# A change to a kernel

A Trainium2 kernel in Tile. Each change is traced through the code before it is run; then its result is given, and at the end why.

## The inputs

From the reference program:

~~~python
D_MODEL = 1024
BATCH = 1
SEQ = 1024
DEPTH = 2
N_EVEN = (DEPTH + 1) // 2
N_ODD = DEPTH // 2
HG_HEADS = 4
HG_DK = 128
HG_DV = 128
HG_WIDTH = HG_HEADS * HG_DK
HG_CHUNK = 32
CV_CH = D_MODEL - HG_HEADS * HG_DV
CV_K = 31
IN_COLS = 4 * HG_WIDTH + 2 * CV_CH
POOL_WINDOWS = (2, 4, 8, 16)
POOL_GROUPS = len(POOL_WINDOWS)
POOL_CH = D_MODEL // POOL_GROUPS
MEM_LEN = 256
XA_HEADS = 4
XA_DH = D_MODEL // XA_HEADS
D_FF = -(-(8 * D_MODEL) // (3 * 256)) * 256
ALPHA = (2 * DEPTH) ** 0.25
BETA = (8 * DEPTH) ** -0.25
LN_EPS = 1e-5
RMS_EPS = 1e-6
kernel_name = "hgrn2_conformer_pool_hybrid_deepnorm"
_drawn_inputs = setup_inputs
def setup_inputs(seed: int = 0) -> dict:
    key = jax.random.key(seed)
    ks = jax.random.split(key, 32)
    f32 = jnp.float32
    nrm = lambda k, shape, scale: jax.random.normal(k, shape, f32) * scale
    gain = lambda k, shape: 1.0 + 0.02 * jax.random.normal(k, shape, f32)
    bias = lambda k, shape: 0.02 * jax.random.normal(k, shape, f32)
    d = D_MODEL
    return {
        "x": jax.random.normal(ks[0], (BATCH, SEQ, d), f32),
        "mem": jax.random.normal(ks[1], (BATCH, MEM_LEN, d), f32),
        "lb_param": nrm(ks[2], (DEPTH + 1, HG_WIDTH), 0.1),
        "mem_ln_g": gain(ks[3], (d,)),
        "mem_ln_b": bias(ks[4], (d,)),
        "ab_w_in": nrm(ks[5], (N_EVEN, d, IN_COLS), d ** -0.5),
        "hg_norm_g": gain(ks[6], (N_EVEN, HG_HEADS * HG_DV)),
        "cv_w": nrm(ks[7], (N_EVEN, CV_K, 1, CV_CH), CV_K ** -0.5),
        "cv_b": bias(ks[8], (N_EVEN, CV_CH)),
        "cv_ln_g": gain(ks[9], (N_EVEN, CV_CH)),
        "cv_ln_b": bias(ks[10], (N_EVEN, CV_CH)),
        "ab_w_out": nrm(ks[11], (N_EVEN, d, d), BETA * d ** -0.5),
        "pool_w": nrm(ks[12], (N_ODD, POOL_GROUPS, POOL_CH, POOL_CH), BETA * POOL_CH ** -0.5),
        "pool_scale": gain(ks[13], (N_ODD, d)),
        "ln_mix_g": gain(ks[14], (DEPTH, d)),
        "ln_mix_b": bias(ks[15], (DEPTH, d)),
        "xa_wq": nrm(ks[16], (DEPTH, d, d), d ** -0.5),
        "xa_wk": nrm(ks[17], (DEPTH, d, d), d ** -0.5),
        "xa_wv": nrm(ks[18], (DEPTH, d, d), d ** -0.5),
        "xa_wo": nrm(ks[19], (DEPTH, d, d), BETA * d ** -0.5),
        "ln_xa_g": gain(ks[20], (DEPTH, d)),
        "ln_xa_b": bias(ks[21], (DEPTH, d)),
        "ffn_wg": nrm(ks[22], (DEPTH, d, D_FF), d ** -0.5),
        "ffn_wu": nrm(ks[23], (DEPTH, d, D_FF), d ** -0.5),
        "ffn_wd": nrm(ks[24], (DEPTH, D_FF, d), BETA * D_FF ** -0.5),
        "ln_ffn_g": gain(ks[25], (DEPTH, d)),
        "ln_ffn_b": bias(ks[26], (DEPTH, d)),
    }
def setup_inputs(seed=0):
    import zlib
    import numpy as np
    out = dict(_drawn_inputs(seed))
    spreads = {}
    factors = {'lb_param': 6.198,
     'mem_ln_g': 8.0,
     'mem_ln_b': 5.569,
     'hg_norm_g': 8.0,
     'cv_b': 8.0,
     'cv_ln_g': 8.0,
     'cv_ln_b': 8.0,
     'pool_scale': 8.0}
    for name, (base, spread) in spreads.items():
        noise = np.random.default_rng([zlib.crc32(name.encode()), seed]).standard_normal(out[name].shape)
        drawn = base * np.exp(spread * noise) if base else spread * noise
        out[name] = __import__('jax').numpy.asarray(drawn.astype(out[name].dtype))
    for name, factor in factors.items():
        out[name] = (out[name] * factor).astype(out[name].dtype)
    return out
~~~

## The kernel

This version passes the check below. Parts that the changes do not touch are left out, as marked.

~~~python
from contextlib import ExitStack
import concourse.bass as bass
import concourse.tile as tile
from concourse import mybir
from concourse._compat import with_exitstack
F32 = mybir.dt.float32
F32R = mybir.dt.float32r
BF16 = mybir.dt.bfloat16
U32 = mybir.dt.uint32
AF = mybir.ActivationFunctionType
ALU = mybir.AluOpType
AX = mybir.AxisListType
P = 128
S = 1024
D = 1024
DC = D // P
NT = S // P
FF = 2816
NFF = FF // P
HF = NFF // 2
MEM = 256
HEADS = 4
CH = 32
CVK = 31
DEPTH = 2
ALPHA = (2 * DEPTH) ** 0.25
LN_EPS = 1e-5
RMS_EPS = 1e-6
SM_SCALE = (D // HEADS) ** -0.5
POOL_WINDOWS = (2, 4, 8, 16)
ORDER_A = (1, 2, 5, 6, 3, 7, 4)
ORDER_D = (1, 5, 6, 3, 7, 4, 2)
ORDER_P = (1, 2, 6, 5, 7, 3, 4)
CHAIN = {1: 1, 6: 1, 7: 1, 4: 1, 5: 5, 3: 5, 2: 2}
ENDS = (4, 3, 2)
DOWN_A = {1: 0, 2: 1, 4: 2, 5: 3, 6: 4, 7: 5, 3: 6}
DOWN_B = {1: (0, 0), 5: (0, 1), 6: (1, 1), 4: (1, 0)}
AFFINE = {(1, 2): ((0, "vector"), (4, "gpsimd")), (1, 3): ((1, "vector"),), (1, 4): ((2, "vector"), (5, "gpsimd")),
          (1, 5): ((3, "vector"),), (5, 1): ((6, "gpsimd"),), (5, 3): ((7, "vector"),)}
C_LB = 0
C_HG = C_LB + 12
C_CVW = C_HG + 4
C_CVB = C_CVW + 4 * CVK
C_CLG = C_CVB + 4
C_CLB = C_CLG + 4
C_XG = C_CLB + 4
C_XB = C_XG + 8 * DEPTH
C_END = C_XB + 8 * DEPTH
K_ID = 0
K_CAUSAL = K_ID + P
K_CHUNK = K_CAUSAL + P
K_PREV = K_CHUNK + 4
K_BAND = K_PREV + 4 * 16
K_END = K_BAND + 4 * 2 * P
class Weights:
    def __init__(self, k):
        self.k = k
        self.items = []
        self.pos = self.loaded = self.split = 0
        self.split_ahead = 1
        self.lo_engine = ("vector",)
    def add(self, src, shape, scale=None, raw=False, page=False):
        self.items.append(dict(src=src, shape=shape, scale=scale, keep=raw or page, page=page))
    def load(self, parts=None):
        k, it = self.k, self.items[self.loaded]
        if it["page"]:
            it["raw"] = k.page(f"wp{self.loaded}", it["shape"])
        else:
            it["raw"] = k.raw.tile([P] + it["shape"], F32, tag="raw", name=f"raw{self.loaded}")
        if parts is None:
            k.nc.sync.dma_start(it["raw"], it["src"])
        else:
            for c in parts:
                k.nc.sync.dma_start(it["raw"][:, c, :], it["src"][:, c, :])
        self.loaded += 1
        return it["raw"]
    def parts(self):
        k, it, n = self.k, self.items[self.split], self.split
        it.pop("raw")
        it["hi"] = k.page(f"wh{n}", it["shape"], F32R)
        it["lo"] = k.page(f"wl{n}", it["shape"], F32R)
        self.split += 1
        return it["hi"], it["lo"]
    def split_next(self):
        k, it, n = self.k, self.items[self.split], self.split
        if it["keep"]:
            self.split += 1
            return
        raw = it.pop("raw")
        if it["scale"] is not None:
            r4 = raw.rearrange("p (g u) c -> p g u c", u=2)
            k.nc.vector.tensor_tensor(r4, r4, it["scale"](), op=ALU.mult)
        hi = k.page(f"wh{n}", it["shape"], F32R)
        lo = k.page(f"wl{n}", it["shape"], F32R)
        k.nc.scalar.copy(hi, raw)
        eng = getattr(k.nc, self.lo_engine[n % len(self.lo_engine)])
        eng.tensor_tensor(lo, raw, hi.bitcast(F32), op=ALU.subtract)
        it["hi"], it["lo"] = hi, lo
        self.split += 1
    def ahead(self, n_split, n_dma):
        while self.split < min(len(self.items), self.pos + n_split):
            if self.loaded <= self.split:
                self.load()
            self.split_next()
        while self.loaded < min(len(self.items), self.pos + n_dma):
            self.load()
    def take(self):
        self.ahead(1, 1)
        it = self.items[self.pos]
        self.pos += 1
        self.ahead(self.split_ahead, self.split_ahead + 3)
        return it.pop("raw") if it["keep"] else (it.pop("hi"), it.pop("lo"))
class Kern:
    def __init__(self, ctx, tc, a):
        self.tc, self.nc, self.a = tc, tc.nc, a
        nc = self.nc
        self.pool = ctx.enter_context(tc.tile_pool(name="pages", bufs=a["n_pages"]))
        self.raw = ctx.enter_context(tc.tile_pool(name="rawp", bufs=4))
        dram = ctx.enter_context(tc.tile_pool(name="dram", bufs=1, space=bass.MemoryType.DRAM))
        self.xD = [dram.tile([P, D], F32, name=f"xD{t}") for t in range(NT)]
        self.hD = [dram.tile([7, P, min(2, HF - c), 512], F32, name=f"hD{c}") for c in range(0, HF, 2)]
        self.memT = [dram.tile([P, 4, MEM], F32, name=f"memT{q}") for q in range(2)]
        self.tmp = ctx.enter_context(tc.tile_pool(name="tmp", bufs=4))
        self.small = ctx.enter_context(tc.tile_pool(name="small", bufs=16))
        self.cst = ctx.enter_context(tc.tile_pool(name="cst", bufs=1))
        self.psum = ctx.enter_context(tc.tile_pool(name="psum", bufs=8, space=bass.MemoryType.PSUM))
        self.n = 0
        self.w = Weights(self)
        self.bg = []
        self.bg2 = []
        self.bg3 = []
        self.credit = [0.0, 0.0]
        self.later = []
        self.AT = [None, None]
    def page(self, name, shape, dt=F32):
        self.n += 1
        return self.pool.tile([P] + shape, dt, tag="pg", name=f"{name}_{self.n}")
    def t2(self, name, shape, dt=F32, tag="t2", bufs=4):
        self.n += 1
        return self.tmp.tile([P] + shape, dt, tag=tag, bufs=bufs, name=f"{name}_{self.n}")
    def sm(self, name, n):
        self.n += 1
        return self.small.tile([P, n], F32, tag="sm", name=f"{name}_{self.n}")
    def ps(self, name, shape=(512,)):
        self.n += 1
        return self.psum.tile([P] + list(shape), F32, tag="ps", name=f"{name}_{self.n}")
    @staticmethod
    def _step(q, n):
        while q and n > 0:
            try:
                next(q[0])
                n -= 1
            except StopIteration:
                q.pop(0)
    def pump(self, n=1, n2=1):
        self._step(self.bg3, 1)
        for i, (q, c) in enumerate(((self.bg, n), (self.bg2, n2))):
            self.credit[i] += c
            k = int(self.credit[i])
            self.credit[i] -= k
            self._step(q, k)
    def drain(self):
        while self.bg or self.bg2:
            self.pump()
    def mm3(self, out, lh, ll, rh, rl, start, stop, more=False):
        mm = self.nc.tensor.matmul
        mm(out, ll, rh, start=start, stop=False, skip_group_check=more)
        mm(out, lh, rl, start=False, stop=False, skip_group_check=more)
        mm(out, lh, rh, start=False, stop=stop, skip_group_check=more)
    def split(self, hi, lo, src, lo_engine="vector"):
        self.nc.scalar.copy(hi, src)
        getattr(self.nc, lo_engine).tensor_tensor(lo, src, hi.bitcast(F32), op=ALU.subtract)
    def ln_params(self, g, b, n=D):
        nc = self.nc
        gt, bt = self.page("lng", [n]), self.page("lnb", [n])
        nc.sync.dma_start(gt, g.unsqueeze(0).broadcast_to([P, n]))
        nc.sync.dma_start(bt, b.unsqueeze(0).broadcast_to([P, n]))
        return gt, bt
    def rstd(self, out, var, eps):
        nc = self.nc
        nc.gpsimd.tensor_scalar(out, var, 1.0, eps, op0=ALU.mult, op1=ALU.add)
        nc.gpsimd.tensor_tensor(out, out, self.mhalf, op=ALU.pow)
    def ln_stats(self, parts, eps=LN_EPS):
        nc = self.nc
        st = self.sm("st", 6 * len(parts))
        mv = self.sm("mv", 3)
        for i, p in enumerate(parts):
            nc.vector.bn_stats(st[:, 6 * i:6 * i + 6], p)
        nc.vector.bn_aggr(mv[:, 0:2], st.rearrange("p (a b) -> p a b", b=6))
        self.rstd(mv[:, 2:3], mv[:, 1:2], eps)
        return mv
    def add_res(self, x, ps, eh, first=True, acc=None):
        sl = x[:, eh * 512:eh * 512 + 512]
        acc = None if acc is None else acc[:, eh:eh + 1]
        if first or acc is not None:
            self.nc.vector.scalar_tensor_tensor(sl, sl, ALPHA if first else 1.0, ps, op0=ALU.mult, op1=ALU.add, accum_out=acc)
        else:
            self.nc.vector.tensor_tensor(sl, sl, ps, op=ALU.add)
    def ln_a(self, x, st):
        nc = self.nc
        nc.vector.tensor_scalar(st[:, 2:3], st[:, 0:1], st[:, 1:2], -1.0 / D, op0=ALU.add, op1=ALU.mult)
        nc.scalar.activation(self.sq, x, AF.Square, bias=st[:, 2:3], accum_out=st[:, 3:4])
        nc.gpsimd.tensor_scalar(st[:, 3:4], st[:, 3:4], 1.0 / D, LN_EPS, op0=ALU.mult, op1=ALU.add)
        nc.gpsimd.tensor_tensor(st[:, 4:5], st[:, 3:4], self.mhalf, op=ALU.pow)
    def ln_b(self, x, st, gb):
        nc = self.nc
        nc.vector.scalar_tensor_tensor(x, x, st[:, 2:3], gb[0], op0=ALU.add, op1=ALU.mult)
        nc.vector.scalar_tensor_tensor(x, x, st[:, 4:5], gb[1], op0=ALU.mult, op1=ALU.add)
    def ln_n(self, x, st):
        nc = self.nc
        nc.gpsimd.tensor_tensor(st[:, 5:6], st[:, 2:3], st[:, 4:5], op=ALU.mult)
        nc.scalar.activation(x, x, AF.Identity, bias=st[:, 5:6], scale=st[:, 4:5])
    def transpose(self, out, x):
        self.nc.tensor.transpose(out, x, self.ident)
    def consts(self):
        nc, a = self.nc, self.a
        self.par = self.cst.tile([P, C_END], F32, name="par")
        nc.sync.dma_start(self.par, a["par"])
        self.kc = self.cst.tile([P, K_BAND], F32, name="kc")
        nc.sync.dma_start(self.kc, a["consts"][:, 0:K_BAND])
        self.ident = self.kc[:, K_ID:K_ID + P]
        self.causal = self.kc[:, K_CAUSAL:K_CAUSAL + P].bitcast(U32)
        self.prev = self.kc[:, K_PREV:K_PREV + 64].rearrange("p (a b) -> p a b", b=16)
        self.chmask = self.kc[:, K_CHUNK:K_CHUNK + 4]
        self.mhalf_t = self.cst.tile([P, 1], F32, name="mhalf_t")
        nc.gpsimd.memset(self.mhalf_t, -0.5)
        self.mhalf = self.mhalf_t[:, 0:1]
        self.sq = self.cst.tile([P, D], BF16, name="sq")
    def lower_bound(self):
        nc = self.nc
        lbp = self.par[:, C_LB:C_LB + 12]
        lbt = self.cst.tile([P, 32], F32, name="lbt")
# ... lines 233 to 236 left out
        for r in range(3):
            nc.vector.tensor_tensor(e[:, 4 * r:4 * r + 4], lbp[:, 4 * r:4 * r + 4], m, op=ALU.subtract)
        nc.scalar.activation(e, e, AF.Exp)
        nc.vector.tensor_tensor(s, e[:, 0:4], e[:, 4:8], op=ALU.add)
# ... lines 241 to 244 left out
    def load_xT(self):
        self.XH, self.XL = [[], []], [[], []]
        w = self.w
        dma = self.nc.sync.dma_start
        raws = [[self.page("xraw", [2, 512]) for _ in range(4)] for _ in range(2)]
        cuts = (slice(0, 1), slice(1, 2), slice(2, DC))
        r0 = w.load(cuts[:1])
        dma(raws[0][0][:, 0, :], self.a["xT"][0, 0, :, 0, :])
        for c in cuts[1:]:
            dma(r0[:, c, :], w.items[0]["src"][:, c, :])
        dma(raws[0][0][:, 1, :], self.a["xT"][0, 0, :, 1, :])
        for dp in range(1, 4):
# ... lines 257 to 261 left out
        for h in range(2):
            for dp, raw in enumerate(raws[h]):
                hi, lo = self.page("xh", [2, 512], F32R), self.page("xl", [2, 512], F32R)
                if h == 0 and dp == 0:
                    wh, wl = w.parts()
                    self.split(wh[:, cuts[0], :], wl[:, cuts[0], :], r0[:, cuts[0], :])
                    self.split(hi[:, 0, :], lo[:, 0, :], raw[:, 0, :])
                    for c in cuts[1:]:
                        self.split(wh[:, c, :], wl[:, c, :], r0[:, c, :])
                    self.split(hi[:, 1, :], lo[:, 1, :], raw[:, 1, :])
                else:
                    self.split(hi, lo, raw)
                self.XH[h].append(hi)
                self.XL[h].append(lo)
            if h == 0:
                w.split_next()
    def xT_of(self, h, kc):
        return self.XH[h][kc // 2][:, kc % 2, :], self.XL[h][kc // 2][:, kc % 2, :]
    def proj(self, banks, halves=(0, 1), pump=(1.3, 0.6), w=None, ahead=False):
        wh, wl = w or self.w.take()
        for kc in range(DC):
            for h in halves:
                xh, xl = self.xT_of(h, kc)
                self.mm3(banks[h], wh[:, kc, :], wl[:, kc, :], xh, xl, kc == 0, kc == DC - 1)
            self.pump(*pump)
            if ahead and kc in (2, 5):
                self.w.ahead(2 + (kc == 5), 4)
    def conv_taps(self, g, u):
        nc = self.nc
        acc = self.cacc[g] = self.page("cacc", [S])
        w = self.par[:, C_CVW + g * CVK:C_CVW + (g + 1) * CVK]
        nc.vector.tensor_scalar(acc, u, w[:, CVK - 1:CVK], self.par[:, C_CVB + g:C_CVB + g + 1],
                                op0=ALU.mult, op1=ALU.add)
        yield
        for s in range(1, CVK):
            j = CVK - 1 - s
            nc.vector.scalar_tensor_tensor(acc[:, s:], u[:, :S - s], w[:, j:j + 1], acc[:, s:],
                                           op0=ALU.mult, op1=ALU.add)
            yield
    def y_page(self, i, k, c):
        if (i, k, c // 2) not in self.Y:
            self.Y[i, k, c // 2] = self.page("y", [2, 512])
        return self.Y[i, k, c // 2][:, c % 2, :]
    def conv_norm(self):
        nc = self.nc
        live = {}
        for t in range(NT + 2):
            if t < NT:
# ... lines 310 to 314 left out
                yield
                nc.vector.tensor_scalar(live[t], pt, mv[:, 0:1], mv[:, 2:3], op0=ALU.subtract, op1=ALU.mult)
            yield
            if t >= 2:
# ... lines 319 to 348 left out
        nc.scalar.activation(kt, b, AF.Exp, scale=-1.0)
# ... lines 350 to 358 left out
    def hgrn_core(self, h, qt, kt, ke, dec, vf, sg):
# ... lines 360 to 377 left out
        def stage_b(t):
            vk, vm, sc = live[t]
            pd = self.ps("hgd")
            nc.tensor.matmul(pd, vk[:, P:2 * P], vm.rearrange("p a b -> p (a b)"), start=True, stop=True)
            for c in range(4):
                n = 4 * t + c
                if n == S // CH - 1:
                    break
                new = self.ssp.tile([P, P], F32, tag="st", name=f"state{h}_{n}")
                nc.vector.scalar_tensor_tensor(new, sst[n], dec[:, n:n + 1], pd[:, c * P:(c + 1) * P],
                                               op0=ALU.mult, op1=ALU.add)
                sst.append(new)
# ... lines 390 to 403 left out
        def stage_d(t):
            on, po, ss = live[(t, "o")]
            nc.scalar.activation(on, po[:, 0:P], AF.Copy, scale=ss[:, 1:2])
        def stage_e(t):
            on = live.pop((t, "o"))[0]
            i, j = divmod(t, 4)
            if j == 0:
                oT[i] = self.ps("hgt")
            self.transpose(oT[i][:, j * P:(j + 1) * P], on)
            if j == 3:
                sl = slice(i * 512, i * 512 + 512)
                nc.vector.scalar_tensor_tensor(self.y_page(i, 0, h), oT[i], self.par[:, C_HG + h:C_HG + h + 1], sg[:, sl],
                                               op0=ALU.mult, op1=ALU.mult)
                self.y_ready[i] += 1
# ... lines 418 to 432 left out
    def mixer0(self):
# ... lines 434 to 437 left out
        self.ssp = self.ctx0.enter_context(self.tc.tile_pool(name="ssp", bufs=10))
        self.smb = []
        for i in range(3):
            self.smb.append(self.ssp.tile([P, P], F32, tag=f"sc{i}", bufs=1, name=f"sc{i}"))
            nc.gpsimd.memset(self.smb[i], 0.0)
        self.szero = self.ssp.tile([P, P], F32, tag="sz", bufs=1, name="szero")
        nc.gpsimd.memset(self.szero, 0.0)
        self.rmask = self.ssp.tile([P, S], BF16, tag="rm", bufs=1, name="rmask")
# ... lines 446 to 493 left out
    def out_operands(self):
        A, B = {}, {}
        for k in (1, 2):
            B[k] = [self.w.take() for _ in range(2)]
        while self.y_ready[0] < 4:
            self.pump()
        A[1] = [self.Y[0, 0, g] for g in range(2)]
        self.sides = A, B
        self.src = self.operands7(ORDER_A, lambda j, g: A[j][g], lambda j, g: B[j][g], 2)
        self.made = [next(self.src) for _ in range(2)]
    def mixer0_out(self):
# ... lines 505 to 508 left out
        A, B = self.sides
        take2 = lambda: [self.w.take() for _ in range(2)]
        Y = lambda i, k: [self.Y[i, k, g] for g in range(2)]
        def load(t):
            x[t] = self.page("x", [D])
            nc.sync.dma_start(x[t], self.a["x"][t * P:(t + 1) * P, :])
        def add(j, p, b):
            self.add_block(j, b, x[p], x[p + 4], sts[p], sts[p + 4])
            if j == 3:
                self.ln_a(x[p], sts[p])
            if j == 4:
                self.w.ahead(4 + (p + 1) // 2, 7)
                self.ln_a(x[p + 4], sts[p + 4])
                if p > 1:
                    self.ln_b(x[p + 2], sts[p + 2], gb)
        def hook(j, g):
            if j == 1:
                if g == 0:
# ... lines 527 to 557 left out
        self.last = [lambda t=t: self.ln_b(x[t], sts[t], gb) for t in (6, 7)]
# ... lines 559 to 574 left out
        for _ in range(14):
# ... lines 576 to 587 left out
    def mem_load(self):
        self.M = [self.w.take() for _ in range(2)]
# ... lines 590 to 602 left out
    def mem_k(self):
        self.KH, self.KL = [], []
        self.mem_load()
        yield from self.mem_proj(self.KH, self.KL)
    def mem_v(self, load):
        self.VH, self.VL = [], []
        if load:
            self.mem_load()
        yield from self.mem_proj(self.VH, self.VL)
        self.M = None
# ... lines 613 to 633 left out
    def combos_B(self, B, step, eng):
# ... lines 635 to 647 left out
        else:
            for g in range(2):
                tt(B[2][g], B[2][g], B[6][g], op=ALU.subtract)
            B[4] = B[2]
    def down_B(self, eng):
        tt, take = eng.tensor_tensor, self.w.take
        T, T3, B22, B21 = {}, {}, {}, {}
        def get(j, g):
            if j == 1:
                r = T[g] = take()
            elif j == 5:
                T3[g], r = take(), T[g]
                tt(r, T3[g], r, op=ALU.subtract)
            elif j == 7:
                r = T3.pop(g)
                tt(r, B22.pop(g), r, op=ALU.subtract)
            elif j == 6:
                B22[g], r = take(), T[g]
                tt(r, B22[g], r, op=ALU.subtract)
            elif j == 4:
                B21[g], r = take(), T.pop(g)
                tt(r, B21[g], r, op=ALU.subtract)
            elif j == 3:
                r = B22[g]
            else:
                r = B21.pop(g)
            return r
        return get
    def operands7(self, order, fa, fb, ng, fast=()):
        for j in order:
            for g in range(ng):
                r = []
                for f, eng in ((fa, "vector" if (j, g) in fast else "gpsimd"), (fb, "vector")):
                    src = f(j, g)
                    hi, lo = self.page("dh", list(src.shape[1:]), F32R), self.page("dl", list(src.shape[1:]), F32R)
                    self.split(hi, lo, src, eng)
                    r += [hi, lo]
                yield r
    def seven(self, order, made, src, ng, nc, look, add, hook, outer):
        left = 7 * ng
        def mm(bank, o, p, g, j):
            tk = slice(p * P, (p + 1) * P)
            for i in range(o[0].shape[1]):
                c = 2 * g + i
                self.mm3(bank, o[0][:, i, tk], o[1][:, i, tk], o[2][:, i, :], o[3][:, i, :], c == 0 and j == CHAIN[j], c == nc - 1,
                         j != CHAIN[j])
        chains = {}
        for j in order:
            hold = []
            for g in range(ng):
                hook(j, g)
                if g == 0:
                    if j == CHAIN[j]:
                        chains[j] = [self.ps(f"D{j}") for _ in range(4)]
                    banks = chains[CHAIN[j]]
                while len(made) < min(look(j), left):
                    made.append(next(src))
                o = made.pop(0)
                left -= 1
                if j == order[-1] and g >= outer:
                    hold.append((g, o))
                    continue
                for p in range(4):
                    mm(banks[p], o, p, g, j)
                    self.pump()
            for p in range(4):
                for g, o in hold:
                    mm(banks[p], o, p, g, j)
                add(j, p, banks[p])
                if j in ENDS:
                    banks[p] = None
    def add_block(self, j, b, x0, x1, s0, s1):
        x, st, eh, first = {1: (x0, None, 0, True), 2: (x0, s0, 0, False), 6: (x0, None, 1, True), 3: (x0, s0, 1, False),
                            5: (x1, None, 1, True), 7: (x1, s1, 1, False), 4: (x1, s1, 0, True)}[j]
        self.add_res(x, b, eh, first=first, acc=st)
# ... lines 723 to 739 left out
    def spill(self, ts):
        for t in ts:
            self.nc.scalar.dma_start(self.xD[t], self.x[t])
    def scores_T(self, h):
        f = self.blocks_T(self.x[4 * h:4 * h + 4])
        self.AT[h] = (f[:2], f[2:])
    def build_A(self):
        nc = self.nc
        KH, KL = self.KH, self.KL
        self.w.split_ahead = 2
        self.w.lo_engine = ("vector",)
        A, B = {}, {}
# ... lines 752 to 789 left out
    def softmax(self, p, pool):
# ... lines 791 to 793 left out
        nc.vector.tensor_scalar(nb, mx, -SM_SCALE, 0.0, op0=ALU.mult, op1=ALU.add)
        yield True
        for h in range(HEADS):
            nc.scalar.activation(p[:, h, :], p[:, h, :], AF.Exp, bias=nb[:, h:h + 1], scale=SM_SCALE, accum_out=sm[:, h:h + 1])
        yield True
        nc.vector.reciprocal(rs, sm)
        if pool:
            nc.gpsimd.tensor_tensor(p, p, rs.unsqueeze(2).broadcast_to([P, HEADS, MEM]), op=ALU.mult)
            return
        for h in range(HEADS):
            nc.vector.tensor_scalar(p[:, h, :], p[:, h, :], rs[:, h:h + 1], None, op0=ALU.mult)
    def softmaxes(self, ts):
        live = []
        todo = [self.softmax(self.Pm[t], t in (1, 2, 3, 4, 5, 6, 7)) for t in ts]
        while todo or live:
            if todo:
                live.append(todo.pop(0))
            for g in reversed(live[:]):
                if next(g, None) is None:
                    live.remove(g)
            yield
    def attn_scores(self):
# ... lines 816 to 818 left out
        A, B = self.sides
        first = self.softmaxes(range(4))
        def half(t, eh):
            if Pm[t] is None:
                Pm[t] = self.page("p", [HEADS, MEM])
            return Pm[t][:, 2 * eh:2 * eh + 2, :].rearrange("p a b -> p (a b)")
        def add(j, p, b):
            q, eh = {1: (p, 0), 2: (p, 0), 6: (p, 1), 3: (p, 1), 5: (p + 4, 1), 7: (p + 4, 1), 4: (p + 4, 0)}[j]
            if j in (2, 3, 7):
                tt(half(q, eh), b, half(q, eh), op=ALU.add)
            else:
                nc.scalar.copy(half(q, eh), b)
        def hook(j, g):
            if j == 6 and g == 0:
                self.combos_B(B, 3, nc.vector)
                self.combos_A(A, 3, nc.gpsimd)
            if j in (7, 4):
                next(first)
            if j == 4 and g == 1:
                self.w.ahead(4, 6)
        self.seven(ORDER_A, self.made, self.src, 2, 4, lambda j: 4 if j in (3, 7) else 3, add, hook, 2)
        next(first)
        self.first = first
    def build_VWo(self):
        nc = self.nc
        VH, VL = self.VH, self.VL
        self.w.split_ahead = 2
        A, B = {}, {}
# ... lines 847 to 850 left out
        for h in range(HEADS):
            if h == 3:
                self.w.split_ahead = 1
            if h % 2 == 0:
                for k in ((1, "12"), (2, 3))[h // 2]:
                    B[k] = [self.page("B", [2, 512]) for _ in range(2)]
            wo = [self.w.take() for _ in range(2)]
            for mc in range(2):
                if h == 0 and mc == 0:
                    next(self.first)
                next(rest, None)
                for n in range(2):
# ... lines 863 to 872 left out
                    else:
                        nc.scalar.copy(b, pv)
                if h == 1 and mc == 0:
                    f = self.blocks_T(view[:4])
                    A.update({1: f[:2], 2: f[2:]})
            if h == 2:
                self.src = self.operands7(ORDER_A, lambda j, g: A[j][g], lambda j, g: B[j][g], 2)
            if h >= 2:
                self.made.append(next(self.src))
            if h >= 2:
                for t in (0, 1) if h == 2 else (2, 3):
                    self.x[t] = self.page("x", [D])
                    nc.sync.dma_start(self.x[t], self.xD[t])
        self.made.append(next(self.src))
        self.combos_B(B, 0, nc.vector)
        f = self.blocks_T(view[4:])
# ... lines 889 to 891 left out
    def attn_out(self, layer):
        nc = self.nc
        x = self.x
        A, B = self.sides
        sts = [self.sm("lst", 6) for _ in range(NT)]
        self.w.lo_engine = ("gpsimd",)
        def add(j, p, b):
            if j == 4 and p == 0:
                self.ffn_first_half(layer)
            self.add_block(j, b, x[p], x[p + 4], sts[p], sts[p + 4])
            if j == 3:
                self.ln_a(x[p], sts[p])
            if j == 4:
                self.ln_a(x[p + 4], sts[p + 4])
                if p:
                    self.ln_n(x[p + 3], sts[p + 3])
        def hook(j, g):
            if j == 1:
                if g == 0:
# ... lines 911 to 916 left out
            if (j, g) in ((2, 1), (5, 0)):
                for t in (4 + 2 * (j == 5), 5 + 2 * (j == 5)):
                    x[t] = self.page("x", [D])
                    nc.sync.dma_start(x[t], self.xD[t])
            if j == 6 and g == 0:
                self.combos_B(B, 3, nc.vector)
# ... lines 923 to 928 left out
            if j == 4:
                self.spill((2 * g, 2 * g + 1))
        self.seven(ORDER_A, self.made, self.src, 2, 4, lambda j: 4 if j in (3, 7) else 3, add, hook, 0)
        self.ln_n(x[-1], sts[-1])
    def block(self, pages):
        r = []
        for p in pages:
            hi, lo = self.page("xh", [2, 512], F32R), self.page("xl", [2, 512], F32R)
            self.split(hi, lo, p)
            r += [(hi[:, j, :], lo[:, j, :]) for j in range(2)]
        return r
    def ffn_first_half(self, layer):
        self.XF = self.blocks_T(self.x[:4], layer, (5, 7))
        self.XB = {1: self.block(self.XF[:2]), 2: self.block(self.XF[2:])}
    def ffn(self, layer):
        nc = self.nc
        tt = nc.vector.tensor_tensor
        X = self.XB
        f0, self.XF = self.XF, None
        def operand(src, lo_engine="vector"):
            pg = self.page("op", [2, 4, P], F32R)
            nc.scalar.copy(pg[:, 0], src)
            getattr(nc, lo_engine).tensor_tensor(pg[:, 1], src, pg[:, 0].bitcast(F32), op=ALU.subtract)
            return [(pg[:, 0, k, :], pg[:, 1, k, :]) for k in range(4)]
        def operands(order, lo_engine="vector"):
            r0, r1 = self.w.take(), self.w.take()
            a11, a12, a21, a22 = r0[:, :4], r0[:, 4:], r1[:, :4], r1[:, 4:]
            s = self.page("s", [2, 4, P])
            s1, s2 = s[:, 0], s[:, 1]
            eng = getattr(nc, lo_engine).tensor_tensor
            done = set()
            def need(n):
                if n in done:
                    return
                done.add(n)
                if n == 1:
                    eng(s1, a21, a22, op=ALU.add)
                elif n == 2:
                    need(1)
                    eng(s2, s1, a11, op=ALU.subtract)
                elif n == 3:
                    need(1)
                    eng(a21, a11, a21, op=ALU.subtract)
                else:
                    need(2)
                    eng(a12, a12, s2, op=ALU.subtract)
            src = {1: a11, 2: a12, 3: a12, 4: a22, 5: s1, 6: s2, 7: a21}
            for j in order:
                if j in (3, 5, 6, 7):
                    need({3: 4, 5: 1, 6: 2, 7: 3}[j])
                yield operand(src[j], lo_engine)
        def product(bank, w, x, first):
            for k in range(4):
                self.mm3(bank, w[k][0], w[k][1], x[k][0], x[k][1], k == 0 and first, k == 3, not first)
        later = self.later
        def store(c, h):
            a11, a21, a12, a22 = h[0][:, 0, :], h[0][:, 1, :], h[1][:, 0, :], h[1][:, 1, :]
            s12, s34 = self.page("s12", [2, 512]), self.page("s34", [2, 512])
            s1, s2, s3, s4 = s12[:, 0, :], s12[:, 1, :], s34[:, 0, :], s34[:, 1, :]
            gp = nc.gpsimd.tensor_tensor
            gp(s1, a21, a22, op=ALU.add)
            gp(s3, a11, a21, op=ALU.subtract)
            gp(s2, s1, a11, op=ALU.subtract)
            gp(s4, a12, s2, op=ALU.subtract)
            dst = self.hD[c // 2][:, :, c % 2, :]
            def put(lo, src):
                return lambda: nc.scalar.dma_start(dst[lo:lo + src.shape[1]].rearrange("s p n -> p s n"), src)
            later.extend([(0, put(0, h[0][:, 0:1, :])), (0, put(1, h[1])), (3, put(3, s12)), (4, put(5, s34))])
        def finish(m, st, i, j, add, bank):
            g = st["g"][i][:, j, :]
            if m % 2 == 0:
                if add is None:
                    nc.scalar.activation(g, bank, AF.Silu)
                else:
                    tt(g, bank, add, op=ALU.add)
                    nc.scalar.activation(g, g, AF.Silu)
            else:
                h = st["h"][i][:, j, :]
                if add is None:
                    tt(h, bank, g, op=ALU.mult)
                else:
                    tt(h, bank, add, op=ALU.add)
                    tt(h, h, g, op=ALU.mult)
                st["n"] += 1
                if st["n"] == 4:
                    store(m // 2, st["h"])
        pair = {}
        def state(m):
            if m % 2 == 0:
                pair["g"] = [self.page("sg", [2, 512]) for _ in range(2)]
                return dict(g=pair["g"])
            return dict(g=pair["g"], h=[self.page("hf", [2, 512]) for _ in range(2)], n=0)
        self.w.split_ahead = 1
        self.w.lo_engine = ("vector",)
        w4 = [self.w.take() for _ in range(2)]
        st = [state(0)]
        st.append(state(1))
        def plain(i, m, j, mid=None):
            b = self.ps("pl")
            w = w4[2 * i + m]
            for kc in range(DC):
                x = (X[1] if kc < 4 else X[2]) if j == 0 else (X[0] if kc < 4 else X[3])
                self.mm3(b, w[0][:, kc, :], w[1][:, kc, :], x[kc % 4][0], x[kc % 4][1], kc == 0, kc == DC - 1)
                if kc == 4 and mid is not None:
                    mid()
            self.emit_later()
            finish(m, st[m], i, j, None, b)
        f1 = []
        plain(0, 0, 0)
        plain(0, 1, 0)
        w4 += [self.w.take() for _ in range(2)]
        self.spill(range(4, NT))
        plain(1, 0, 0, lambda: f1.extend(self.blocks_T(self.x[4:], layer)))
        X[0] = self.block(f1[:2])
        X[3] = self.block(f1[2:])
        plain(1, 1, 0)
        for i in range(2):
            tt(f0[i], f1[i], f0[i], op=ALU.subtract)
        X[5] = self.block(f0[:2])
        plain(0, 0, 1)
        for i in range(2):
            tt(f0[i], f1[2 + i], f0[i], op=ALU.subtract)
        X[6] = self.block(f0[:2])
        plain(0, 1, 1)
        for i in range(2):
            tt(f1[i], f1[2 + i], f1[i], op=ALU.subtract)
        X[7] = self.block(f1[:2])
        plain(1, 0, 1)
        self.w.split_ahead = 0
        order = ORDER_P
        def all_ops():
            for m in range(2, NFF):
                yield from operands(order)
        src = all_ops()
        made = [next(src) for _ in range(3)]
        for i in range(2):
            tt(f0[2 + i], f0[2 + i], f0[i], op=ALU.subtract)
        X[4] = self.block(f0[2:])
        plain(1, 1, 1)
        X.pop(0)
        f0 = f1 = w4 = None
        stream = [(m, j) for m in range(2, NFF) for j in order]
        self.down_ops = self.down_operands()
        self.down_made = []
        banks, u = {}, {}
        for n, (m, j) in enumerate(stream):
            left = len(stream) - n
            while len(made) < min(4, left):
                made.append(next(src))
            if j == 1:
                st = state(m)
            w = made.pop(0)
            if j == CHAIN[j]:
                banks[j] = self.ps(f"P{j}")
            b = banks[CHAIN[j]]
            product(b, w, X[j], j == CHAIN[j])
            if left <= 7:
                X[j] = None
            if left in (3, 1):
                self.down_made.append(next(self.down_ops))
            self.emit_later()
            if j in (1, 6, 5):
                u[j] = self.t2("u", [512])
                nc.scalar.copy(u[j], b)
            elif j == 2:
                finish(m, st, 0, 0, u.pop(1), b)
            elif j == 7:
                finish(m, st, 1, 1, u.pop(5), b)
            elif j == 3:
                finish(m, st, 0, 1, u.pop(6), b)
            else:
                finish(m, st, 1, 0, None, b)
            if j in ENDS:
                banks.pop(CHAIN[j])
            b = None
        self.XB = X = w = None
        pair.clear()
        st = None
        self.ffn_down(layer)
    def emit_later(self):
        run = [f for n, f in self.later if n <= 0]
        self.later[:] = [(n - 1, f) for n, f in self.later if n > 0]
        for f in run:
            f()
    def down_operands(self):
        return self.operands7(ORDER_D, lambda j, g: self.w.take(), self.down_B(self.nc.vector), len(self.hD))
    def ffn_down(self, layer):
        nc = self.nc
        self.w.split_ahead = 0
        self.w.lo_engine = ("gpsimd",)
        x = self.x = [None] * NT
        sts = [self.sm("lst", 5) for _ in range(NT)]
        gb, gx = [], []
        def norm_b(t):
            self.ln_b(x[t], sts[t], gb)
            if layer == DEPTH - 1:
                nc.sync.dma_start(self.a["out"][t * P:(t + 1) * P, :], x[t])
        def add(j, p, b):
            if j == 2 and p:
                norm_b(p - 1)
            self.add_block(j, b, x[p], x[p + 4], sts[p], sts[p + 4])
            if j == 4:
                self.ln_a(x[p + 4], sts[p + 4])
            if j == 2:
                self.ln_a(x[p], sts[p])
                if layer < DEPTH - 1 and p < 2:
                    self.w.ahead(2 * p + 2, 2 * p + 4)
        def hook(j, g):
            self.emit_later()
            if j == 1 and g < 4:
                for t in (g, g + 4):
                    x[t] = self.page("x", [D])
                    nc.sync.dma_start(x[t], self.xD[t])
            if j == 1 and g == 0:
                gx.extend(self.ln_params(self.a["ln_xa_g"][layer], self.a["ln_xa_b"][layer]))
            for t, eng in AFFINE.get((j, g), ()):
                eng = getattr(nc, eng)
                eng.tensor_tensor(x[t], x[t], gx[0], op=ALU.mult)
                eng.tensor_tensor(x[t], x[t], gx[1], op=ALU.add)
            if j == 4 and g == 0:
                gb.extend(self.ln_params(self.a["ln_ffn_g"][layer], self.a["ln_ffn_b"][layer]))
            if j == 2 and 1 <= g < 5:
                norm_b(3 + g)
        self.seven(ORDER_D, self.down_made, self.down_ops, len(self.hD), HF, lambda j: 6 if j in (4, 2) else 4, add, hook, 1)
        self.down_ops = self.down_made = None
        self.last = (x[3], sts[3], gb)
        if layer == DEPTH - 1:
            x, st = x[3], sts[3]
            nc.vector.scalar_tensor_tensor(x, x, st[:, 2:3], gb[0], op0=ALU.add, op1=ALU.mult)
            for i, q in enumerate((nc.scalar, nc.sync)):
                sl = slice(i * 512, i * 512 + 512)
                nc.vector.scalar_tensor_tensor(x[:, sl], x[:, sl], st[:, 4:5], gb[1][:, sl], op0=ALU.mult, op1=ALU.add)
                q.dma_start(self.a["out"][3 * P:4 * P, sl], x[:, sl])
    def mixer1(self):
        nc = self.nc
        pscale = self.pscale = self.page("pscale", [D])
        nc.sync.dma_start(pscale, self.a["pool_scale"].broadcast_to([P, D]))
        self.band = []
        for i in range(2):
            self.band.append(self.page("band", [4, P]))
            nc.sync.dma_start(self.band[i], self.a["consts"][:, K_BAND + i * 512:K_BAND + (i + 1) * 512].rearrange(
                "p (a b) -> p a b", b=P))
        self.w.split_ahead = 2
        for n, _ in enumerate(self.mem_k()):
            if n == 8:
                self.ln_b(*self.last)
        filler = self.mem_v(False)
        gb = self.ln_params(self.a["ln_mix_g"][1], self.a["ln_mix_b"][1])
        pw = [self.w.take() for _ in range(2)]
        def window(t):
            ph, pl = self.page("ph", [8, P], F32R), self.page("pl", [8, P], F32R)
            for q in range(2):
                pt = self.ps("pp", (4, P))
                for j in range(4):
                    c = 4 * q + j
                    g = c // 2
                    cs = slice(c * P, (c + 1) * P)
                    nc.tensor.matmul(pt[:, j, :], self.x[t][:, cs], self.band[0 if t == 0 else 1][:, g, :], start=True, stop=t == 0)
                    if t > 0:
                        nc.tensor.matmul(pt[:, j, 0:16], self.xlast[:, cs], self.prev[:, g, :], start=False, stop=True)
                self.split(ph[:, 4 * q:4 * q + 4, :], pl[:, 4 * q:4 * q + 4, :], pt)
            return ph, pl
        nxt = window(0)
        for t in range(NT):
# ... lines 1193 to 1198 left out
                po = self.ps("py")
# ... lines 1200 to 1212 left out
                next(filler, None)
            if t == 5:
                self.scores_T(0)
        self.ln_b(self.x[-1], prev, gb)
    def plan(self):
        a, w = self.a, self.w
        def mem_k(l, extra=None, at=8):
            for q in range(2):
                w.add(self.memT[q], [4, MEM])
            for i in range(8):
                if i == at:
                    extra()
                w.add(a["wk"][l, i], [8, P])
        def wout(eh):
            for kp in range(4):
                w.add(a["w_out"][eh, kp], [2, 512], page=True)
        def mem_v(l):
            for i in range(8):
                w.add(a["wv"][l, i], [8, P])
        def attn(l):
            for i in range(8):
                w.add(a["wqT"][l, i], [8, P])
            for i in range(8):
                w.add(a["xa_wo"][l, i * P:(i + 1) * P, :], [D])
        def ffn(l):
            for c in range(2):
                w.add(a["wg"][l, HF * c], [8, P])
                w.add(a["wu"][l, HF * c], [8, P])
            for m in range(2, NFF):
                for r in range(2):
                    w.add(a["wg" if m % 2 == 0 else "wu"][l, m // 2 + HF * r], [8, P], raw=True)
            for j in ORDER_D:
                for g, h in enumerate(self.hD):
                    w.add(h[DOWN_A[j]], [min(2, HF - 2 * g), 512], raw=True)
                    if j in DOWN_B:
                        r, c = DOWN_B[j]
                        w.add(a["wd"][l, r, c, :, 2 * g:min(2 * g + 2, HF), :], [min(2, HF - 2 * g), 512], page=True)
        for i in range(24):
            w.add(a["w_in"][i], [8, P])
        mem_k(0, lambda: wout(0), 7)
        wout(1)
        for q in range(2):
            w.add(self.memT[q], [4, MEM])
        mem_v(0)
        attn(0)
        ffn(0)
        mem_k(1)
        for i in range(2):
            w.add(a["pool_w"][i], [4, 256], (lambda i: lambda: self.pscale[:, i * 512:(i + 1) * 512].rearrange(
                "p (g c) -> p g c", c=256).unsqueeze(2).broadcast_to([P, 2, 2, 256]))(i))
        mem_v(1)
        attn(1)
        ffn(1)
    def build(self):
        a = self.a
        stop = a.get("stop", 99)
        self.plan()
        with ExitStack() as c0:
            self.ctx0 = c0
            self.mixer0()
            self._step(self.bg2, 1000)
            self.bg2.append(self.conv_norm())
            for n, _ in enumerate(self.mem_k()):
                if n == 0:
                    self.w.lo_engine = ("vector",)
                if n == 49:
                    self.out_operands()
                self.pump(1, 0.5)
            self.mixer0_out()
        for n, _ in enumerate(self.mem_v(True)):
            if n in (2, 4, 6):
                self.spill((n - 2, n - 1))
            if n in (10, 16):
                self.last.pop(0)()
            if n == 20:
                self.scores_T(0)
# ... lines 1289 to 1291 left out
        for l in range(DEPTH):
# ... lines 1293 to 1302 left out
            self.dump(4, self.x)
    def dump(self, i, tiles, lo=None):
        if "dbg" in self.a:
            for j, t in enumerate(tiles):
                s = t.rearrange("p a b -> p (a b)") if len(t.shape) == 3 else t
                if lo is not None:
                    q = self.page("dbg", [D])
                    self.nc.vector.tensor_tensor(q, t.bitcast(F32), lo[j].bitcast(F32), op=ALU.add)
                    s = q
                self.nc.sync.dma_start(self.a["dbg"][i, j], s)
@with_exitstack
def trunk_kernel(ctx: ExitStack, tc: tile.TileContext, **a):
    a.setdefault("n_pages", 44)
    ctx.enter_context(tc.manual_schedule())
    Kern(ctx, tc, a).build()
def layout(inp):
    import numpy as np
    f = {k: np.asarray(v) for k, v in inp.items()}
    def cols(w):
        l, d, n = w.shape
        return w.reshape(l, d // P, P, n // P, P).transpose(0, 3, 2, 1, 4)
    def ch(v, r):
        return v.reshape(r, 4, P).transpose(2, 0, 1).reshape(P, r * 4)
    order = []
    for g in range(4):
# ... lines 1328 to 1346 left out
    wq = f["xa_wq"].reshape(DEPTH, 8, P, 8, P).transpose(0, 1, 4, 3, 2)
    out = dict(
        x=f["x"][0],
        xT=f["x"][0].reshape(2, 512, 4, 2, P).transpose(0, 2, 4, 3, 1),
# ... lines 1351 to 1354 left out
        pool_scale=f["pool_scale"], wqT=wq, wk=cols(f["xa_wk"]), wv=cols(f["xa_wv"]), xa_wo=f["xa_wo"],
        wg=cols(f["ffn_wg"]), wu=cols(f["ffn_wu"]), wd=f["ffn_wd"].reshape(DEPTH, 2, HF, P, 2, 512).transpose(0, 1, 4, 3, 2, 5),
        ln_mix_g=f["ln_mix_g"], ln_mix_b=f["ln_mix_b"], ln_xa_g=f["ln_xa_g"], ln_xa_b=f["ln_xa_b"],
        ln_ffn_g=f["ln_ffn_g"], ln_ffn_b=f["ln_ffn_b"],
    )
    return {k: np.ascontiguousarray(v) for k, v in out.items()}
def kernel(**inputs):
    import concourse.bacc as bacc
    from concourse.bass_utils import run_bass_kernel_spmd
    nc = bacc.Bacc("TRN2", target_bir_lowering=False, num_devices=1, dynamic_dma_scratch_size=1024)
    arrays = layout(inputs)
    aps = {k: nc.dram_tensor(f"in_{k}", v.shape, mybir.dt.from_np(v.dtype), kind="ExternalInput").ap() for k, v in arrays.items()}
    aps["out"] = nc.dram_tensor("out_x", (S, D), F32, kind="ExternalOutput").ap()
    with tile.TileContext(nc) as tc:
        trunk_kernel(tc, **aps)
    r = run_bass_kernel_spmd(nc, [{f"in_{k}": v for k, v in arrays.items()}], core_ids=[0])
    return r.results[0]["out_x"].reshape(1, S, D)
~~~

## The check

Each version is built for the chip and then run in the instruction-level simulator with its race detector on. The run must end, and the outputs must be finite and agree with the reference within bounds. A version can fail by a data race, a semaphore race, a deadlock, NaN or inf, wrong values, a read of memory that it has not written, or a refusal by the build. The simulator fills memory that was never written with NaN and refuses most reads of bytes that still belong to an earlier tile. Tile gives a tile its slot at its first write; tiles of one tag take their slots in the order in which the code first writes them, while other ready work may be reordered; a deadlock over slots is found when the kernel is built.

## Change 1, to the kernel above

~~~diff
--- before.py
+++ after.py
@@ -59,16 +59,16 @@
         self.pos = self.loaded = self.split = 0
         self.split_ahead = 1
         self.lo_engine = ("vector",)
-    def add(self, src, shape, scale=None, raw=False, page=False):
-        self.items.append(dict(src=src, shape=shape, scale=scale, keep=raw or page, page=page))
+    def add(self, src, shape, scale=None, raw=False, page=False, dt=F32):
+        self.items.append(dict(src=src, shape=shape, scale=scale, keep=raw or page, page=page, dt=dt))
     def load(self, parts=None):
         k, it = self.k, self.items[self.loaded]
         if it["page"]:
-            it["raw"] = k.page(f"wp{self.loaded}", it["shape"])
+            it["raw"] = k.page(f"wp{self.loaded}", it["shape"], it["dt"])
         else:
-            it["raw"] = k.raw.tile([P] + it["shape"], F32, tag="raw", name=f"raw{self.loaded}")
+            it["raw"] = k.raw.tile([P] + it["shape"], it["dt"], tag="raw", name=f"raw{self.loaded}")
         if parts is None:
-            k.nc.sync.dma_start(it["raw"], it["src"])
+            k.nc.sync.dma_start(it["raw"].bitcast(F32), it["src"])
         else:
             for c in parts:
                 k.nc.sync.dma_start(it["raw"][:, c, :], it["src"][:, c, :])
@@ -118,7 +118,7 @@
         self.raw = ctx.enter_context(tc.tile_pool(name="rawp", bufs=4))
         dram = ctx.enter_context(tc.tile_pool(name="dram", bufs=1, space=bass.MemoryType.DRAM))
         self.xD = [dram.tile([P, D], F32, name=f"xD{t}") for t in range(NT)]
-        self.hD = [dram.tile([7, P, min(2, HF - c), 512], F32, name=f"hD{c}") for c in range(0, HF, 2)]
+        self.hD = [dram.tile([2, 7, P, min(2, HF - c), 512], F32, name=f"hD{c}") for c in range(0, HF, 2)]
         self.memT = [dram.tile([P, 4, MEM], F32, name=f"memT{q}") for q in range(2)]
         self.tmp = ctx.enter_context(tc.tile_pool(name="tmp", bufs=4))
         self.small = ctx.enter_context(tc.tile_pool(name="small", bufs=16))
@@ -986,14 +986,32 @@
             s12, s34 = self.page("s12", [2, 512]), self.page("s34", [2, 512])
             s1, s2, s3, s4 = s12[:, 0, :], s12[:, 1, :], s34[:, 0, :], s34[:, 1, :]
             gp = nc.gpsimd.tensor_tensor
+            dst = self.hD[c // 2][:, :, :, c % 2, :]
+            last = c == HF - 1
+            part = {}
+            def split(k, src):
+                part[k] = self.page("sh", [2, 512], F32R)
+                nc.scalar.copy(part[k], src)
+                gp(src.bitcast(F32R), src, part[k].bitcast(F32), op=ALU.subtract)
+            def split11():
+                nc.scalar.copy(a21.bitcast(F32R), a11)
+                gp(a11.bitcast(F32R), a11, a21, op=ALU.subtract)
+            def put(to, src):
+                nc.scalar.dma_start(to.rearrange("s p n -> p s n"), src.bitcast(F32))
+            def put2(k, lo, src):
+                put(dst[1, lo:lo + 2], part.pop(k))
+                later.append((2, lambda: put(dst[0, lo:lo + 2], src)))
             gp(s1, a21, a22, op=ALU.add)
             gp(s3, a11, a21, op=ALU.subtract)
             gp(s2, s1, a11, op=ALU.subtract)
+            if last:
+                split11()
             gp(s4, a12, s2, op=ALU.subtract)
-            dst = self.hD[c // 2][:, :, c % 2, :]
-            def put(lo, src):
-                return lambda: nc.scalar.dma_start(dst[lo:lo + src.shape[1]].rearrange("s p n -> p s n"), src)
-            later.extend([(0, put(0, h[0][:, 0:1, :])), (0, put(1, h[1])), (3, put(3, s12)), (4, put(5, s34))])
+            n = (0, 1, 1, 1, 1, 2, 2) if last else (0, 1, 1, 2, 3, 3, 4)
+            for at, f in zip(n, (lambda: split(1, h[1]), lambda: put2(1, 1, h[1]),
+                                 lambda: (last or split11(), later.append((0 if last else 3, lambda: put(dst[:, 0], h[0])))),
+                                 lambda: split(3, s12), lambda: split(5, s34), lambda: put2(3, 3, s12), lambda: put2(5, 5, s34))):
+                later.append((at, f))
         def finish(m, st, i, j, add, bank):
             g = st["g"][i][:, j, :]
             if m % 2 == 0:
@@ -1111,7 +1129,14 @@
         for f in run:
             f()
     def down_operands(self):
-        return self.operands7(ORDER_D, lambda j, g: self.w.take(), self.down_B(self.nc.vector), len(self.hD))
+        fb = self.down_B(self.nc.vector)
+        for j in ORDER_D:
+            for g in range(len(self.hD)):
+                r = [self.w.take() for _ in range(2)]
+                src = fb(j, g)
+                r += [self.page("dh", list(src.shape[1:]), F32R), self.page("dl", list(src.shape[1:]), F32R)]
+                self.split(r[2], r[3], src)
+                yield r
     def ffn_down(self, layer):
         nc = self.nc
         self.w.split_ahead = 0
@@ -1149,7 +1174,7 @@
                 gb.extend(self.ln_params(self.a["ln_ffn_g"][layer], self.a["ln_ffn_b"][layer]))
             if j == 2 and 1 <= g < 5:
                 norm_b(3 + g)
-        self.seven(ORDER_D, self.down_made, self.down_ops, len(self.hD), HF, lambda j: 6 if j in (4, 2) else 4, add, hook, 1)
+        self.seven(ORDER_D, self.down_made, self.down_ops, len(self.hD), HF, lambda j: 4, add, hook, 1)
         self.down_ops = self.down_made = None
         self.last = (x[3], sts[3], gb)
         if layer == DEPTH - 1:
@@ -1243,7 +1268,8 @@
                     w.add(a["wg" if m % 2 == 0 else "wu"][l, m // 2 + HF * r], [8, P], raw=True)
             for j in ORDER_D:
                 for g, h in enumerate(self.hD):
-                    w.add(h[DOWN_A[j]], [min(2, HF - 2 * g), 512], raw=True)
+                    for part in (1, 0):
+                        w.add(h[part, DOWN_A[j]], [min(2, HF - 2 * g), 512], page=True, dt=F32R)
                     if j in DOWN_B:
                         r, c = DOWN_B[j]
                         w.add(a["wd"][l, r, c, :, 2 * g:min(2 * g + 2, HF), :], [min(2, HF - 2 * g), 512], page=True)
~~~

### Trace

1. The diff, in order.
 - `Weights.add`/`load`: items carry `dt`. The DMA writes through `.bitcast(F32)`. Page items may be F32R under tag `pg`.
 - `hD`: each DRAM tile gains a leading axis of 2. Part 1 holds hi, part 0 holds lo, with seven blocks each.
 - `store`: new `sh` pages in tag `pg`, ScalarE rounding copies, GpSimd in-place subtractions, and a new list of delays into `later`.
 - `down_operands`: two `take()` calls for A in place of a raw item and a split. B is still split.
 - `ffn_down`: the lookahead is 4 for every j.
 - `plan`: per (j, g), the hi page, the lo page, then `wd` where `j in DOWN_B`.

2. Does the item order match the takes? `plan` adds part 1, part 0, then `wd` for j in 1, 5, 6, 4. The generator takes twice, then `fb` takes exactly for j = 1, 5, 6, 4. `o[0]` is hi and `o[1]` is lo, which is what `mm3(bank, o[0], o[1], ...)` expects. Closed.

3. Are hi and lo in the right parts? `split11` puts rounded a11 into a21 and `a11 - a21` into a11. `put(dst[:, 0], h[0])` sends h[0][:, 0] (lo) to part 0 and h[0][:, 1] (hi) to part 1. `put2` sends `part.pop(k)` to `dst[1, ...]` and the residual source to `dst[0, ...]`. Shapes: `dst[:, 0]` is [2, P, 512], rearranged to [P, 2, 512], equal to h[0]. The layouts agree.

4. Is a raw value overwritten before its last use? For c < 10, s1, s3, s2 and s4 are issued before any deferred split, and `split11` runs from a lambda later. For c = 10, `split11()` comes after s3 and s2, the last readers of a21 and a11, and s4 needs only a12 and s2. The split of h[1] runs from `later`, after s4. Closed by that order.

5. Are the new operands legal? GpSimd `tensor_tensor` reads and writes SBUF pages only, ScalarE copies SBUF to SBUF, and the DMAs view both sides as F32, so none casts. Nothing in PSUM is given to GpSimd. Closed.

6. Is every block of `hD` written in program order before the load that fetches it? For the earlier chunks c ≤ 9, the last `store` is at m = 19, and seven stream trips of m = 21 run `emit_later`. Its delay list (0,1,1,2,3,3,4) has the block-0 put appended with 3 when its entry of delay 1 runs, so that put is out on trip 6 after the store. Blocks at delays 3 and 4 append their lo puts with 2, a few hooks into the down phase; the first loads there want block 0 only, and DOWN_A[5] = 3 comes after six groups. These are fine.

7. Chunk c = 10, the only one in `hD[5]`. ORDER_P ends with 4, so `st["n"] == 4` is reached at left = 1. In that trip `emit_later()` runs before `finish`, so nothing of this store is emitted in the stream. `later` receives delays (0,1,1,1,1,2,2).
 - Hook (1,0) calls `emit_later`: runs `split(1, h[1])`; the rest become 0,0,0,0,1,1.
 - Hook (1,1): runs `put2(1,1,h[1])`, then the third lambda. With `last` true it does only `later.append((0, put(dst[:, 0], h[0])))`. `run` was already built, so the put is not emitted here. `split(3)` and `split(5)` also run.
 - Hook (1,2): emits the put of block 0.

8. The matching loads. Number the down items D0 on; for j = 1 each g has three: D0..D2 for g0, and D15 (hi), D16 (lo), D17 (`wd`) for g5. `split_ahead` is 0, so `take` of Dk ends with `ahead(0, 3)`, and `loaded` reaches D(k+3).
 - `left in (3, 1)` makes g0 and g1: takes D0..D5, loads through D8.
 - `seven`, (1,0): hook, then `made` grows from 2 to 4, making g2 and g3. Takes D6..D11, loads through D14.
 - (1,1): hook, then `made` grows from 3 to 4, making g4. Take D12 loads D15, take D13 loads D16, take D14 loads D17.
 - (1,2): hook, and only here is the put of step 7 emitted.
So D15 = `hD[5][1, 0]` and D16 = `hD[5][0, 0]` are read one hook before their only write.

9. Could something else order or fill them? `put2(1, 1, ...)` at hook (1,1) writes `dst[1, 1:3]`, not index 0. No other code writes `hD[5]`. Tile derives dependencies in traced order, so here it sees a read followed by a write and makes the put wait for the load. That rules out a race but preserves the stale read. Before the change the put of block 0 had delay 0, was emitted at hook (1,0), and D10 was loaded in that same trip after the hook, so the old count was sound.

10. Consequence by layer. In layer 0, `hD[5]` index 0 has never been written, and the simulator fills it with NaN. D15 and D16 become the stationary hi and lo of group 5 for j = 1. `mm3` accumulates them into all four D1 banks, and `add_block` puts the sums into x[0..3]. In layer 1 the same loads would fetch layer 0's block, finite but wrong had layer 0 been clean.

11. Page pressure, tag `pg`, 44 slots. Around making (3,0), T, T3 and B22 hold 18, x holds 8, operands up to 16, and prefetch 2 or 3, a sum near or just over 44. The waiting split needs a page from an operand of j = 6, whose matmuls need only pages already made and banks already open, so TensorE can move on and release four. No cycle appears in the printed lines. The lookahead of 4 instead of 6 lowers the demand for j = 4 and 2. Some risk stays for the FFN tail, where `sh` pages and h pages live longer.

12. Weighing. The early load of `hD[5]` block 0 holds on every schedule, since it is fixed by traced order. A slot deadlock at build is only possible. The forecast is that unwritten DRAM delivers NaN into the first down projection and on into x and the output. The never-written read is the cause; the NaN is what the simulator would be expected to report.

Verdict before the run: it produces NaN or inf (chance of passing: 4 in 100).

### Result

The version produced NaN or inf.

~~~text
NonfiniteError: hD10_78 has 65536 nan elements, 100%
~~~

## Why change 1 failed

Another version passed the same check. Against the failing version:

~~~diff
--- before.py
+++ after.py
@@ -1007,7 +1007,7 @@
             if last:
                 split11()
             gp(s4, a12, s2, op=ALU.subtract)
-            n = (0, 1, 1, 1, 1, 2, 2) if last else (0, 1, 1, 2, 3, 3, 4)
+            n = (0, 1, 0, 1, 1, 2, 2) if last else (0, 1, 1, 2, 3, 3, 4)
             for at, f in zip(n, (lambda: split(1, h[1]), lambda: put2(1, 1, h[1]),
                                  lambda: (last or split11(), later.append((0 if last else 3, lambda: put(dst[:, 0], h[0])))),
                                  lambda: split(3, s12), lambda: split(5, s34), lambda: put2(3, 3, s12), lambda: put2(5, 5, s34))):
@@ -1174,7 +1174,7 @@
                 gb.extend(self.ln_params(self.a["ln_ffn_g"][layer], self.a["ln_ffn_b"][layer]))
             if j == 2 and 1 <= g < 5:
                 norm_b(3 + g)
-        self.seven(ORDER_D, self.down_made, self.down_ops, len(self.hD), HF, lambda j: 4, add, hook, 1)
+        self.seven(ORDER_D, self.down_made, self.down_ops, len(self.hD), HF, lambda j: 3 if j in (3, 7) else 4, add, hook, 1)
         self.down_ops = self.down_made = None
         self.last = (x[3], sts[3], gb)
         if layer == DEPTH - 1:
~~~

The message names `hD10`, the last tile of `self.hD`. Its 65536 elements are 128 × 512, one whole block, likely `h[1, 0]`; the message does not give the index.

The store for chunk 10 queues after the last stream trip's `emit_later()`. With delays `(0, 1, 1, 1, 1, 2, 2)`, hook (1,0) runs only `split(1, h[1])`. Hook (1,1) runs the third lambda, which appends `(0, put)` after `run` is built, so the put of block 0 is issued at hook (1,2). The loads keep their own count. The stream takes D0 to D5. Trip (1,0) takes to D11 and loads to D14. Trip (1,1) takes D12 to D14 and loads D15 to D17, where D15 and D16 are block 0's hi and lo. They precede their only writer in code order, so Tile has no earlier write to wait for, and the fresh DRAM is NaN. This order comes from the code; the NaN fill from the check.

The repair's third delay 0 appends the put at hook (1,0) and issues it at hook (1,1), before that trip's takes. That cures the order. The lookahead change to 3 for j 3 and 7 begins later and does not bear on this read.

A chip would load leftover DRAM contents in layer 0 and the previous layer's block in layer 1, so it is harmed too (not run).

The trace in hindsight. The verdict was right. Steps 7 and 8 decided it: the put at hook (1,2), the loads of D15 and D16 in trip (1,1).

Step 6 is false in "seven stream trips of m = 21": after m = 19 the trips of m = 20 and m = 21 follow, fourteen. Hence "a few hooks into the down phase" is false for c ≤ 9: their lo puts run on trips 7 and 8 after the store, within the stream. Step 9 is false in "No other code writes `hD[5]`": the other puts write indices 1 to 6 of it; index 0 has the one put.

Step 11's slot doubt is settled for the failing version: it was built and ran to the NaN. That step partly rested on a guess about slot release.

To carry over. When deferred stores feed prefetched loads and a change adds items per take or nests one deferral in another, number both by trip up to the last chunk, and check that each write is issued before the load that reads it.
